# A change to a kernel

A Trainium2 kernel in raw Bass. Each change is traced through the code before it is run; then its result is given, and at the end why.

## The inputs

From the reference program:

~~~python
D_MODEL = 1024
BATCH = 1
SEQ = 256
DEPTH = 2
HEAD_DIM = 64
GROUP_W = D_MODEL // 4
MIX_W = 4 * GROUP_W
DIFF_HEADS = GROUP_W // HEAD_DIM
DIFF_QK_DIM = HEAD_DIM // 2
CONV_W = GROUP_W
CONV_KERNEL = 31
GMLP_HEADS = GROUP_W // HEAD_DIM
GMLP_W = GROUP_W
CHUNK = 128
FOX_HEADS = GROUP_W // HEAD_DIM
FOX_W = GROUP_W
D_FF = ((8 * D_MODEL // 3 + 127) // 128) * 128
Q_BLOCK = 128
N_MOD = 9
EPS = 1e-6
NEG_INF = -1e30
DIFF_Q0 = 0
DIFF_K0 = DIFF_Q0 + DIFF_HEADS * 2 * DIFF_QK_DIM
DIFF_V0 = DIFF_K0 + DIFF_HEADS * 2 * DIFF_QK_DIM
CONV0 = DIFF_V0 + DIFF_HEADS * HEAD_DIM
GMLP0 = CONV0 + 2 * CONV_W
FOX_Q0 = GMLP0 + 2 * GMLP_W
FOX_K0 = FOX_Q0 + FOX_W
FOX_V0 = FOX_K0 + FOX_W
FOX_F0 = FOX_V0 + FOX_W
IN_COLS = FOX_F0 + FOX_HEADS
HG_HEADS = 4
HG_DK = 128
HG_DV = 128
HG_WIDTH = HG_HEADS * HG_DK
HG_CHUNK = 64
AT_HEADS = 8
AT_KV_HEADS = 2
AT_HEAD_DIM = 64
AT_WIDTH = AT_HEADS * AT_HEAD_DIM
AT_KV_WIDTH = AT_KV_HEADS * AT_HEAD_DIM
WINDOW = 128
ATT_BLOCK = 128
def setup_inputs(seed=0):
    out = dict(first_inputs(seed))
    for name, value in second_inputs(seed + 1).items():
        if name != "x":
            out[name + "_2"] = value
    return out
def setup_inputs(seed=0):
    import zlib
    import numpy as np
    out = dict(_drawn_inputs(seed))
    spreads = {}
    factors = {'diff_qk_g': 5.321,
     'diff_out_g': 3.071,
     'conv_b': 4.621,
     'conv_norm_g': 3.65,
     'conv_norm_b': 8.0,
     'gmlp_norm_g': 7.01,
     'gmlp_norm_b': 8.0,
     'fox_qk_g': 8.0}
    for name, (base, spread) in spreads.items():
        noise = np.random.default_rng([zlib.crc32(name.encode()), seed]).standard_normal(out[name].shape)
        drawn = base * np.exp(spread * noise) if base else spread * noise
        out[name] = __import__('jax').numpy.asarray(drawn.astype(out[name].dtype))
    for name, factor in factors.items():
        out[name] = (out[name] * factor).astype(out[name].dtype)
    return out
~~~

## The kernel

This version passes the check below. Parts that the changes do not touch are left out, as marked.

~~~python
from contextlib import ExitStack
import concourse.bass as bass
from concourse import mybir
ALU = mybir.AluOpType
ACT = mybir.ActivationFunctionType
AX = mybir.AxisListType
F32 = mybir.dt.float32
F32R = mybir.dt.float32r
BF16 = mybir.dt.bfloat16
I32 = mybir.dt.int32
U8 = mybir.dt.uint8
P = 128
# ... lines 13 to 16 left out
LAM_INIT = (0.8 - 0.6, 0.8 - 0.6 * 0.7408182206817179)
# ... lines 18 to 23 left out
        self.eng, self.sem, self.k = eng, sem, 0
# ... lines 25 to 28 left out
def program(nc, x, c, ada_w, ada_b, norm_g, ffn1_w_in, ffn1_w_out, ffn2_w_in, ffn2_w_out, w_in, w_out,
# ... lines 30 to 33 left out
    LAYERS, D, NADA = ada_w.shape
    S = x.shape[1]
    KC = D // P
# ... lines 37 to 45 left out
    with ExitStack() as ctx:
# ... lines 47 to 58 left out
        gain = sb("gain", [P, D])
# ... lines 60 to 65 left out
        ident = sb("ident", [P, P])
# ... lines 67 to 76 left out
        prm = sb("prm", [P, 256])
        condT = sb("condT", [P, 3, KC])
        foxg = sb("foxg", [P, 4])
        diffg = sb("diffg", [P, 4])
        dog = sb("dog", [P, 2])
        fb = sb("fb", [4, 2])
        sinkb = sb("sinkb", [P, 16])
        lamb = sb("lamb", [P, 12])
        lbt = sb("lbt", [P, 6, 4])
        la = sb("la", [P, 2, 4])
        l1 = sb("l1", [P, 2, 4])
# ... lines 88 to 124 left out
        acc = c1(3072)
# ... lines 126 to 130 left out
        sel = c1(4, P)
        c1.at = ARENA - 1024
        wsT = c1(8, P)
        adaf = arena[:, 3072:9216].rearrange("p (a b) -> p a b", a=3)
        accg = arena[:, 9216:10240]
        adag = arena[:, 5120:6144]
        T0 = 3072 + 2048 + 5632
        wsn = arena[:, T0:T0 + 1024].rearrange("p (a b) -> p a b", a=8)
        lraw = arena[:, T0 + 1024:T0 + 1280].rearrange("p (a b) -> p a b", a=8)
        lprod = arena[:, T0 + 1280:T0 + 1408].rearrange("p (a b) -> p a b", a=4)
        iot = arena[:, T0 + 1408:T0 + 1664].bitcast(I32)
        dis0 = arena[:, T0 + 1664:T0 + 1792]
        stage = arena[:, T0 + 1792:T0 + 2048].rearrange("p (a b) -> p a b", a=2)
# ... lines 144 to 160 left out
        ps = ctx.enter_context(nc.psum_tensor("ps", [P, 8, 512], F32))
        ACC, PVB, XT, HT, MB = 2, 5, 6, 6, 7
        def sem(name):
            return ctx.enter_context(nc.semaphore(name))
        raw_loaded = [sem(f"raw_loaded{i}") for i in range(3)]
        hi_done, lo_done, unit_used = sem("hi_done"), sem("lo_done"), sem("unit_used")
        x_loaded, c_loaded, out_stored = sem("x_loaded"), sem("c_loaded"), sem("out_stored")
        stage_loaded, smalls_loaded = sem("stage_loaded"), sem("smalls_loaded")
        ada0_loaded = [sem(f"ada0_loaded{i}") for i in range(3)]
        ada0_used = sem("ada0_used")
        adag_loaded, adag_used = sem("adag_loaded"), sem("adag_used")
        adam_loaded = [sem(f"adam_loaded{i}") for i in range(2)]
        adam_used = sem("adam_used")
        acc_zeroed, acc_init, accg_init = sem("acc_zeroed"), sem("acc_init"), sem("accg_init")
        mod_summed, mod_read = sem("mod_summed"), sem("mod_read")
# ... lines 176 to 183 stand in the diff
        acc_done, h_ready, sq_ready, ysq_ready = sem("acc_done"), sem("h_ready"), sem("sq_ready"), sem("ysq_ready")
        xs_ready, xt_done, xh_ready, x_ready = sem("xs_ready"), sem("xt_done"), sem("xh_ready"), sem("x_ready")
        gu_ready, sig_ready = sem("gu_ready"), sem("sig_ready")
        prod_ready, h32_ready = sem("prod_ready"), sem("h32_ready")
        ht_done, hidh_ready, hid_ready = sem("ht_done"), sem("hidh_ready"), sem("hid_ready")
        diag_ready, diag_used = sem("diag_ready"), sem("diag_used")
        ms_ready, y_ready = sem("ms_ready"), sem("y_ready")
        z_copied = [sem("z_copied0"), sem("z_copied1")]
        mix_names = ("convsig", "conv_in", "conv_done", "foxqk_sq", "foxqk_r", "foxqk", "diffqk_sq", "diffqk",
# ... lines 193 to 195 left out
                     "sq", "lam", "sigm", "silu", "hz", "hz1", "hz2", "hz3", "hz4", "ld", "le", "lx", "lmm", "sunk", "esink",
                     "hpv", "hsq", "gates", "branch", "mixed", "mixh", "hcum", "taken", "hgs", "hfin", "att_read")
        s = {n: sem(n) for n in mix_names}
# ... lines 199 to 237 left out
        def acc_ready(eng, n, a):
            if a:
                eng.wait_ge(unit_used, LAST[n] + 4)
# ... lines 241 to 253 left out
        stage_rows = [
# ... lines 255 to 260 left out
        STAGES, STAGE_ROWS = len(stage_rows), (22, 124)
        CB, CG, CN, HLB, HGN, CW = 0, 4, 8, 12, 20, P
        def everywhere(a, n=P):
            return a.partition_broadcast(n)
        smalls = [(foxg[64 * r:64 * r + 64, :], fox_qk_g.rearrange("l t d -> d (l t)")) for r in range(2)]
# ... lines 266 to 275 left out
        SMALLS = len(smalls)
# ... lines 277 to 287 left out
        def _(sp):
            with nc.allow_non_contiguous_dma(reason="a thousand elements, one a partition"):
                sp.dma_start(condT[:, 0, :], c.rearrange("b (m p) -> p (b m)", p=P)).then_inc(c_loaded, 16)
# ... lines 291 to 303 left out
            for L in layers():
                for kind, j, k0 in parts(L.b):
                    n, l = L.sub(j), L.l
                    m = n + 1 if n < 5 else 0
                    if kind == "ffn":
# ... lines 309 to 319 left out
                        def tile_of(two, odd, t):
# ... lines 321 to 323 left out
                            src = ada_chunks[bass.ds(2 * two + ((m // 3) * KC + odd), 1), :,
# ... lines 325 to 327 left out
                        def group(i, two=None, odd=0):
# ... lines 329 to 338 left out
                            if n == 0 and two is not None:
                                sp.wait_ge(adag_used, 2 * two + (odd + 1))
                                sp.sem_inc(sp_waited, 1)
                                src = ada_chunks[bass.ds(2 * two + odd, 1), :, 2048:3072]
                                sp.dma_start(adag, src.rearrange("c p n -> p (c n)")).then_inc(adag_loaded, 16)
# ... lines 344 to 429 left out
        SUMS = (0, 4) + tuple(4 + 6 * i for i in range(1, 6))
        @block.tensor
        def _(pe):
# ... lines 433 to 438 left out
                pe.matmul(o, ah, wl, start=False, stop=False, **kw)
                return pe.matmul(o, ah, wh, start=False, stop=stop, **kw)
            def split_ready(L, k, i=0):
# ... lines 442 to 462 stand in the diff
                pe.wait_ge(mod_read, SUMS[m] + q)
                pe.matmul(ps[:, sumb(m), :], ones_row[:, :], acc[:, 512 * q:512 * q + 512], start=True,
                          stop=True).then_inc(mod_summed, 1)
            def gate0(q):
                if q == 0:
                    pe.wait_ge(adag_used, KC + 1)
                    pe.wait_ge(mod_read, SUMS[1] + 6)
                else:
                    pe.wait_ge(gate0_read, q)
                pe.matmul(ps[:, MB, :], ones_row[:, :], accg[:, 512 * q:512 * q + 512], start=True,
                          stop=True).then_inc(gate0_summed, 1)
            def turn_x(n, a, f):
# ... lines 475 to 477 left out
                for q in range(4):
                    ins = pe.transpose(ps[:, XT + f, q * P:q * P + P],
                                       xs[:, a, 512 * f + q * P:512 * f + q * P + P], ident[:, :])
                ins.then_inc(xt_done, 1)
            def ffn(L, n, j, k0):
                g0, m = L.ffn(j) * GROUPS, (n + 1 if n < 5 else 0)
                def gate_up(k, a, half, first=False):
                    wh, wl = as4(whi, k % 3), as4(wlo, k % 3)
                    t = slice(a * P, a * P + P)
                    if first:
                        pe.wait_ge(x_ready, 4 * n + 2 * a + half + 1)
                    for q in range(4):
                        kc = 4 * half + q
                        ins = tok3(ps[:, a, :], xh[:, kc, t], xl[:, kc, t], wh[:, q, :], wl[:, q, :],
                                   start=(kc == 0), stop=(kc == KC - 1))
                    return ins
                def turn_hid(g):
                    pe.wait_ge(h32_ready, 2 * (g0 + g) + 2)
                    for f in range(2):
                        for a in range(2):
                            ins = pe.transpose(ps[:, HT, f * S + a * P:f * S + a * P + P],
                                               hid32[:, a, f * P:f * P + P], ident[:, :])
                    ins.then_inc(ht_done, 1)
                def down(k, a, fs=(0, 1), last=False):
                    wh, wl = as2(whi, k % 3), as2(wlo, k % 3)
                    t = slice(a * P, a * P + P)
                    for f in fs:
# ... lines 505 to 507 left out
                        for b in range(2):
                            ins = tok3(ps[:, ACC + 2 * a + b, :], ah, al,
# ... lines 510 to 515 stand in the diff
                gate_up(k0, 0, 0, True)
                turn_x(n, 1, 0)
# ... lines 518 to 528 stand in the diff
                    ki = 0 if isinstance(i, int) else i
                    between = sums or (lambda q: None)
                    split_ready(L, k + 2, ki)
                    pe.wait_ge(h32_ready, 2 * (g0 + g) + 1)
                    gate_up(k + 2, 0, 0)
                    between(0)
                    pe.wait_ge(h32_ready, 2 * (g0 + g) + 2)
                    gate_up(k + 2, 1, 0).then_inc(unit_used, 1)
# ... lines 537 to 539 left out
                    gate_up(k + 3, 0, 1).then_inc(gu_ready, 1)
                    between(2)
                    gate_up(k + 3, 1, 1).then_inc(unit_used, 1)
# ... lines 543 to 549 left out
                    down(k + 4, 1).then_inc(unit_used, 1)
# ... lines 551 to 563 left out
                down(k, 1, (1,)).then_inc(unit_used, 1)
                down(k + 1, 1, last=True).then_inc(unit_used, 1)
# ... lines 566 to 621 left out
            def first_units(L, n, k0):
# ... lines 623 to 630 left out
                token_unit(n, k0, 0, 1).then_inc(unit_used, 1)
                token_unit(n, k0, 1, 1).then_inc(unit_used, 1)
# ... lines 633 to 653 left out
            def mix1(L, n, j, k0):
# ... lines 655 to 769 left out
                project(2, 1).then_inc(unit_used, 1)
                project(3, 1).then_inc(unit_used, 1)
            def mix0(L, n, j, k0):
# ... lines 773 to 857 left out
                project(0, 1).then_inc(unit_used, 1)
                modulation(m, 1)
                project(1, 1).then_inc(unit_used, 1)
# ... lines 861 to 864 left out
                project(2, 1).then_inc(unit_used, 1)
# ... lines 866 to 869 left out
                project(3, 1).then_inc(unit_used, 1)
            for L in layers():
                for kind, j, k0 in parts(L.b):
                    (ffn if kind == "ffn" else mix1 if L.b else mix0)(L, L.sub(j), j, k0)
# ... lines 874 to 893 stand in the diff
                if L.b == 0 and unit_form(L, k) == "F":
                    act.activation(as8(whi, k % 3)[:, :, 0:4], as8(raw, k % 3)[:, :, 0:4],
                                   ACT.Copy).then_inc(hi_done, 1)
                else:
                    act.activation(whi[:, k % 3, :], raw[:, k % 3, :], ACT.Copy).then_inc(hi_done, 1)
            def used(L, k, i=0):
                act.wait_ge(unit_used, L.unit(k, i) + 4)
# ... lines 901 to 913 left out
            def upper_x(n, a, f):
                act.wait_ge(xt_done, 4 * n + 2 * a + f + 1)
                act.activation(xh[:, 4 * f:4 * f + 4, a * P:a * P + P],
                               ps[:, XT + f, :].rearrange("p (c t) -> p c t", c=4), ACT.Copy).then_inc(xh_ready, 1)
# ... lines 918 to 939 left out
            def first():
                act.wait_ge(x_loaded, 16)
                for a in range(2):
                    for f in range(2):
                        if a:
# ... lines 945 to 954 stand in the diff
                    for f in range(2):
                        upper_x(0, a, f)
            def summed(m, q):
                act.wait_ge(mod_summed, SUMS[m] + q + 1)
                if q < 2:
                    act.activation(shift[:, 512 * q:512 * q + 512], ps[:, sumb(m), :], ACT.Copy).then_inc(mod_read, 1)
                else:
                    act.activation(gate[:, m % 2, 512 * (q - 4):512 * (q - 4) + 512], ps[:, sumb(m), :], ACT.Copy,
                                   scale=1.0 if m % 3 == 1 else 0.5).then_inc(mod_read, 1)
            def gate0(q):
                act.wait_ge(gate0_summed, q + 1)
                act.activation(gate[:, 0, 512 * q:512 * q + 512], ps[:, MB, :], ACT.Copy,
                               scale=0.5).then_inc(gate0_read, 1)
            def ffn(L, n, j, k0):
                g0, m = L.ffn(j) * GROUPS, (n + 1 if n < 5 else 0)
                def sigmoid(g, a, k=0, i=0):
                    if a:
                        act.wait_ge(unit_used, L.unit(k, i) + 4)
# ... lines 973 to 975 left out
                def upper(g):
                    act.wait_ge(ht_done, g0 + g + 1)
                    if isinstance(g, int) and g == GROUPS - 1:
                        act.activation(lasth, ps[:, HT, :].rearrange("p (c t) -> p c t", c=4),
                                       ACT.Copy).then_inc(hidh_ready, 1)
                    else:
# ... lines 982 to 987 stand in the diff
                with act.Fori(0, GROUPS - 3) as i:
                    hi(L, k0 + 4, i)
# ... lines 990 to 1000 left out
                upper(g)
                hi(L, k + 5)
# ... lines 1003 to 1008 stand in the diff
                hi(L, k + 7)
                if n == 0:
                    gate0(0)
# ... lines 1012 to 1017 stand in the diff
                    hi(L, k + 9)
                upper(g + 2)
            def rs(st, e, y, ms):
                act.wait_ge(ms_ready, e + 1)
                st(act.activation(y, ms, ACT.Ln, bias=epsc[:, 0:1]))
                act.activation(y, y, ACT.Exp, scale=-0.5).then_inc(y_ready, 1)
            def copied(L, i):
                act.wait_ge(z_copied[L.b], L.l * NZ[L.b] + i + 1)
            def softmax(L, a, tile, sink=False):
                act.wait_ge(s["nmax"], seq(L, ROUNDS, a + 1))
                for qb in range(2):
                    for h in range(4):
                        seg = tile[:, h, P:3 * P] if qb else tile[:, h, 0:P]
                        c = 4 * qb + h
                        ins = act.activation(seg, seg, ACT.Exp, bias=nmx[:, c:c + 1], accum_out=ssum[:, c:c + 1])
                if sink:
                    ins = act.activation(sinke[:, :], sinke[:, :], ACT.Exp)
                ins.then_inc(s["probs"], 1)
            def turned_out(L, t, pt):
# ... lines 1037 to 1039 left out
                act.activation(pt, turned, ACT.Copy).then_inc(s["pt"], 1)
            def xo(a, b):
                return xh[:, a:b, :].rearrange("p c t -> p (c t)")
            def mix1(L, n, j, k0):
                l = L.l
                def copy(i):
                    used(L, k0 + i)
                    act.activation(z_dest(i), ps[:, i % 2, :] if i == 8 else ps[:, i % 2, :].rearrange("p (a b) -> p a b", a=2),
                                   ACT.Copy).then_inc(z_copied[1], 1)
                def decay(n):
# ... lines 1050 to 1054 left out
                    act.activation(e[:, :, b:2 * b], up, ACT.Exp).then_inc(s["le"], 1)
                def mixed(half):
                    act.wait_ge(s["branch"], 2 * l + half + 1)
                    c = 4 - 4 * half
                    for p in range(2):
                        act.activation(xo(c + 2 * p, c + 2 * p + 2), u8h[half][:, 512 * p:512 * p + 512],
                                       ACT.Copy).then_inc(s["mixh"], 1)
# ... lines 1062 to 1074 left out
                act.activation(u8h[0], u8h[0], ACT.Ln, bias=ones_col[:, 0:1]).then_inc(s["hz4"], 1)
# ... lines 1076 to 1085 left out
                act.activation(sq8h[0], sq8h[0], ACT.Ln, bias=ones_col[:, 0:1]).then_inc(s["hz4"], 1)
# ... lines 1087 to 1117 left out
                act.activation(hidh[:, :, :].rearrange("p f t -> p (f t)"), ps[:, 5, :], ACT.Copy).then_inc(s["outh"], 1)
# ... lines 1119 to 1157 left out
            def mix0(L, n, j, k0):
# ... lines 1159 to 1179 left out
                act.activation(w, w, ACT.Ln, bias=ones_col[0:4, 0:1]).then_inc(s["fl"], 1)
# ... lines 1181 to 1213 left out
                act.activation(xo(4, 6), zt["gu"], ACT.Copy).then_inc(s["outh"], 1)
# ... lines 1215 to 1220 left out
                act.activation(xo(0, 2), s0f[:, 1024:1536], ACT.Copy).then_inc(s["outh"], 1)
                act.wait_ge(diag_used, TAPS * (l + 1))
                for ch in range(2):
                    act.activation(zt["ca"][:, ch * S:ch * S + S], ps[:, PVB, ch * S:ch * S + S], ACT.Identity,
                                   bias=prm[:, CB + 2 * l + ch:CB + 2 * l + ch + 1]).then_inc(s["conv_done"], 1)
# ... lines 1226 to 1231 left out
                act.activation(xo(6, 8), ps[:, PVB, :], ACT.Copy).then_inc(s["outh"], 1)
# ... lines 1233 to 1238 left out
                act.activation(xo(2, 4), zt["ca"], ACT.Copy).then_inc(s["outh"], 1)
# ... lines 1240 to 1251 left out
        def _(dve):
            tt, ts, stt = dve.tensor_tensor, dve.tensor_scalar, dve.scalar_tensor_tensor
            st = Steps(dve, dve_step)
            dve.drain().then_inc(lo_done, 3)
            dve.memset(ones_d[:, :], 1.0 / D)
            dve.memset(ones_128[:, :], 1.0 / P)
            dve.memset(ones_col[:, :], 1.0)
# ... lines 1259 to 1264 stand in the diff
            st(dve.memset(blk32[:, :], 0.0))
            for g in range(4):
                dve.memset(blk32[32 * g:32 * g + 32, 32 * g:32 * g + 32], 1.0 / 32)
            dve.memset(la[:, 0, :], NEG)
            st(dve.memset(l1[:, 0, :], 0.0))
            def root(w, low, high, eps):
                m, y, t = w[:, 0:1], w[:, 1:2], w[:, 2:3]
                st(stt(m, low, eps, high, ALU.add, ALU.add))
                ts(y.bitcast(I32), m.bitcast(I32), -0.5, MAGIC, ALU.mult, ALU.add)
                st(ts(w[:, 3:4], m, -0.5, None, ALU.mult))
                for _ in range(3):
                    st(stt(t, y, y, w[:, 3:4], ALU.mult, ALU.mult))
                    st(stt(y, t, 1.5, y, ALU.add, ALU.mult))
                return y
            dve.wait_ge(consts_ready, 1)
            tri, gt = nrm[:, 0, 0:P], nrm[:, 1, 0:P]
            st(ts(tri, dis0, 0.0, None, ALU.is_le))
            st(ts(gt, dis0, 0.0, None, ALU.is_lt))
# ... lines 1283 to 1285 left out
            ts(hmask[:, 0, :], xf, 0.0, None, ALU.is_equal)
            st(tt(xf, xf, gt, ALU.mult))
            for n in range(1, 8):
# ... lines 1289 to 1298 stand in the diff
                    if k:
# ... lines 1300 to 1344 stand in the diff
                    a = [as8(t, k % 3)[:, :, 0:4] for t in (wlo, raw, whi)]
                else:
                    a = [t[:, k % 3, :] for t in (wlo, raw, whi)]
                tt(a[0], a[1], a[2].bitcast(F32), ALU.subtract).then_inc(lo_done, 1)
            def used(L, k, i=0):
                dve.wait_ge(unit_used, L.unit(k, i) + 4)
            def newton(st, e, ms, y, t, r):
                dve.wait_ge(y_ready, e + 1)
                st(tt(t, y, y, ALU.mult))
                st(stt(t, ms, EPS, t, ALU.add, ALU.mult))
                st(ts(t, t, -0.5, 1.5, ALU.mult, ALU.add))
                st(tt(r, y, t, ALU.mult))
            def residual(n, a, f):
# ... lines 1358 to 1362 left out
                tt(d, d, rtmp[:, f, :], ALU.add).then_inc(h_ready, 1)
# ... lines 1364 to 1371 left out
            def post_residual(n, a, f, y):
                d = h[:, a, 512 * f:512 * f + 512]
                stt(d, rtmp[:, f, :], y, d, ALU.mult, ALU.add).then_inc(h_ready, 1)
# ... lines 1375 to 1387 left out
            def scale_x(n, a, f):
# ... lines 1389 to 1391 left out
                if n < 6:
                    st(stt(o, h[:, a, c], r, gain[:, c], ALU.mult, ALU.mult))
                    tt(o, o, shift[:, c], ALU.add).then_inc(xs_ready, 1)
                else:
                    dve.wait_ge(gain_loaded, 16 * (n + 1))
                    stt(o, h[:, a, c], r, gain[:, c], ALU.mult, ALU.mult).then_inc(xs_ready, 1)
            def lower_x(n, a, f):
                dve.wait_ge(xh_ready, 4 * n + 2 * a + f + 1)
                d = xh[:, 4 * f:4 * f + 4, a * P:a * P + P]
                tt(xl[:, 4 * f:4 * f + 4, a * P:a * P + P], ps[:, XT + f, :].rearrange("p (c t) -> p c t", c=4),
                   d.bitcast(F32), ALU.subtract).then_inc(x_ready, 1)
            def boundary(n, L, k0):
# ... lines 1404 to 1408 left out
                if n < 6:
                    dve.wait_ge(mod_read, SUMS[n] + 6)
# ... lines 1411 to 1418 left out
                norm_root(n, 1)
                scale_x(n, 1, 0)
                scale_x(n, 1, 1)
# ... lines 1422 to 1440 stand in the diff
                for a in range(2):
                    for f in range(2):
                        lower_x(0, a, f)
            def ada(m, q, two=0):
# ... lines 1445 to 1449 left out
                seg = acc[:, 1024 * (q % 3):1024 * (q % 3) + 1024]
                scalar = condT[:, 2, bass.ds(k, 1)]
                stt(seg, adam[:, at, :], scalar, seg, ALU.mult, ALU.add).then_inc(adam_used, 1)
            def ada_gate(k):
                dve.wait_ge(adag_loaded, 16 * k + 16)
                dve.wait_ge(accg_init, 16)
                dve.wait_ge(adag_used, k + 1)
                stt(accg, adag, condT[:, 2, bass.ds(k, 1)], accg, ALU.mult, ALU.add).then_inc(adag_used, 1)
            def ffn(L, n, j, k0):
# ... lines 1459 to 1464 left out
                def lower(g):
                    dve.wait_ge(hidh_ready, g0 + g + 1)
                    if isinstance(g, int) and g == GROUPS - 1:
                        tt(lastl, ps[:, HT, :].rearrange("p (c t) -> p c t", c=4), lasth.bitcast(F32),
                           ALU.subtract).then_inc(hid_ready, 1)
                    else:
                        tt(hidl[:, :, :].rearrange("p f t -> p (f t)"), ps[:, HT, :],
                           hidh[:, :, :].bitcast(F32).rearrange("p f t -> p (f t)"), ALU.subtract).then_inc(hid_ready, 1)
# ... lines 1473 to 1492 left out
                if m:
                    with dve.Fori(0, KC // 2) as two:
# ... lines 1495 to 1506 left out
                    summed(m, 2)
                product(g + 1, 1)
# ... lines 1509 to 1517 stand in the diff
                if n < SUBS - 1:
                    lo(L, k + 9)
# ... lines 1520 to 1523 left out
            def logits(L, st, a, tile, mask, scale, g=None):
                dve.wait_ge(s["scores"], seq(L, ROUNDS, a + 1))
                stt(tile[:, :, 0:P], sc0, scale, mask[:, 0:P].unsqueeze(1).to_broadcast([P, 4, P]), ALU.mult, ALU.add)
                stt(tile[:, :, P:3 * P], sc1, scale, mask[:, P:3 * P].unsqueeze(1).to_broadcast([P, 4, 2 * P]),
                    ALU.mult, ALU.add).then_inc(s["scores_read"], 1)
                dve.wait_ge(s["scores_read"], seq(L, ROUNDS, a + 1))
                if g is not None:
                    for h in range(4):
                        ins = stt(tile[:, h, :], dist[:, :], -(2.0 ** -(4 * g + h + 1)), tile[:, h, :], ALU.mult, ALU.add)
                    st(ins)
                dve.tensor_reduce(mx[:, 0:4], tile[:, :, 0:P], AX.X, ALU.max)
# ... lines 1535 to 1540 left out
                ts(nmx[:, :], mx[:, :], -1.0, None, ALU.mult).then_inc(s["nmax"], 1)
# ... lines 1542 to 1550 left out
            def rest_out(L, n, c0, c1, src):
                dve.wait_ge(s["outh"], seq(L, OUTS, n))
                tt(xl[:, c0:c1, :].rearrange("p c t -> p (c t)"), src,
                   xh[:, c0:c1, :].bitcast(F32).rearrange("p c t -> p (c t)"), ALU.subtract).then_inc(s["o"], 1)
# ... lines 1555 to 1563 left out
            def mix1(L, n, j, k0):
# ... lines 1565 to 1571 left out
                def spans(n):
# ... lines 1573 to 1576 left out
                    tt(e[:, :, 0:w], hc[:, :, 0:w], hc[:, :, b - 1:b].to_broadcast([P, 1024 // (2 * b), w]),
                       ALU.subtract).then_inc(s["ld"], 1)
# ... lines 1579 to 1590 left out
                def gated(q):
# ... lines 1592 to 1599 left out
                    else:
# ... lines 1601 to 1603 left out
                        tt(u8h[q % 2], u8h[q % 2], sq8h[q % 2], ALU.add).then_inc(s["branch"], 1)
                def mixed(half):
                    c = 4 - 4 * half
                    for p in range(2):
                        dve.wait_ge(s["mixh"], 4 * l + 2 * half + p + 1)
                        o = slice(c + 2 * p, c + 2 * p + 2)
                        tt(xl[:, o, :].rearrange("p c t -> p (c t)"), u8h[half][:, 512 * p:512 * p + 512],
                           xh[:, o, :].bitcast(F32).rearrange("p c t -> p (c t)"), ALU.subtract).then_inc(s["mixed"], 1)
# ... lines 1612 to 1620 left out
                tt(u8h[0], u8h[1], hf, ALU.subtract).then_inc(s["hz1"], 1)
# ... lines 1622 to 1711 left out
            def mix0(L, n, j, k0):
# ... lines 1713 to 1756 left out
                tt(v, v, ngb[:, 1, l:l + 1, :].to_broadcast([P, 2, 256]), ALU.add).then_inc(s["gv"], 1)
# ... lines 1758 to 1761 left out
                ts(f, f, fb[0:4, l:l + 1], None, ALU.add).then_inc(s["fx"], 1)
# ... lines 1763 to 1766 left out
                st(dve.drain())
                st(dve.tensor_tensor_scan(gcum[0:4, 0, P:S], ones_row[0:4, :], f[:, P:S], gcum[0:4, 0, P - 1:P],
                                          ALU.mult, ALU.add))
                ts(gcum[0:4, 1, :], gcum[0:4, 0, :], -1.0, None, ALU.mult).then_inc(s["foxcum"], 1)
# ... lines 1771 to 1803 left out
                tt(s0f, s0f, s1f, ALU.subtract).then_inc(s["pnorm"], 1)
# ... lines 1805 to 1829 left out
                stt(ca2, mean, -4.0, ca2, ALU.mult, ALU.add).then_inc(s["craw"], 1)
# ... lines 1831 to 1852 left out
        @block.gpsimd
        def _(pool):
            st = Steps(pool, pool_step)
# ... lines 1856 to 1867 stand in the diff
            st(pool.memset(amask[:, :], 0.0))
            for at in (0, 2 * P):
                st(pool.affine_select(out=amask[:, at:at + P], in_=amask[:, at:at + P], compare_op=ALU.is_ge,
                                      fill=NEG, base=0, pattern=[[-1, P]], channel_multiplier=1))
            st(pool.iota(iot[:, 0:P], pattern=[[-1, P]], base=0, channel_multiplier=1))
            st(pool.tensor_copy(dis0, iot[:, 0:P]))
# ... lines 1874 to 1879 stand in the diff
                st(pool.memset(acc[:, :], 0.0))
                pool.dma_start(acc[0:1, :], ada_b[m // 3:m // 3 + 1, 3072 * (m % 3):3072 * (m % 3) + 3072]
                               ).then_inc(acc_init, 16)
            def next_gain(n):
# ... lines 1884 to 1886 left out
                src = norm_gains_2[l, 2 * j:2 * j + 1] if b else norm_g[l, j:j + 1]
                pool.dma_start(gain[:, :], src.rearrange("o d -> (o d)").partition_broadcast(P)
                               ).then_inc(gain_loaded, 16)
                if b:
                    pool.dma_start(gate[:, m % 2, :],
                                   norm_gains_2[l, 2 * j + 1:2 * j + 2].rearrange("o d -> (o d)").partition_broadcast(P)
                                   ).then_inc(gate_loaded, 16)
            def diagonals(l):
                for d in range(TAPS):
# ... lines 1896 to 1899 left out
                    pool.tensor_scalar(diag[d % RING], ident[:, :], w, 0.0, ALU.mult, ALU.add).then_inc(diag_ready, 1)
            def late_consts():
# ... lines 1902 to 1910 left out
                pool.drain().then_inc(consts2_ready, 1)
# ... lines 1912 to 1940 left out
~~~

## The check

Each version is built for the chip and then run in the instruction-level simulator with its race detector on. The run must end, and the outputs must be finite and agree with the reference within bounds. A version can fail by a data race, a semaphore race, a deadlock, NaN or inf, wrong values, a read of memory that it has not written, or a refusal by the build. The simulator fills memory that was never written with NaN and refuses most reads of bytes that still belong to an earlier tile.

## Change 1, to the kernel above

~~~diff
--- before.py
+++ after.py
@@ -176,8 +176,7 @@
         gate0_summed, gate0_read = sem("gate0_summed"), sem("gate0_read")
         gain_loaded, gate_loaded = sem("gain_loaded"), sem("gate_loaded")
         consts_ready, consts2_ready, dconsts_ready = sem("consts_ready"), sem("consts2_ready"), sem("dconsts_ready")
-        stage_turned, prm_ready, cond_ready = sem("stage_turned"), sem("prm_ready"), sem("cond_ready")
-        ws_turned = sem("ws_turned")
+        ones_ready, setup_turned, setup_kept = sem("ones_ready"), sem("setup_turned"), sem("setup_kept")
         dve_step, pe_step, act_step, pool_step = sem("dve_step"), sem("pe_step"), sem("act_step"), sem("pool_step")
         sp_waited, pool_waited, dve_waited = sem("sp_waited"), sem("pool_waited"), sem("dve_waited")
         act_setup = sem("act_setup")
@@ -442,21 +441,19 @@
                 pe.wait_ge(lo_done, L.unit(k, i) + 4)
             st = Steps(pe, pe_step)
             pe.drain().then_inc(unit_used, 3)
-            pe.wait_ge(consts_ready, 1)
-            pe.wait_ge(stage_loaded, STAGES * 16)
-            for t, n in enumerate(STAGE_ROWS):
-                ins = pe.transpose(ps[:, 7, t * P:t * P + n], stage[0:n, t, :], ident[0:n, 0:n])
-            ins.then_inc(stage_turned, 1)
-            pe.wait_ge(smalls_loaded, SMALLS * 16)
-            for i in range(8):
-                ins = pe.transpose(ps[:, 4 + i // 4, (i % 4) * P:(i % 4) * P + P], wsn[:, i, :], ident[:, :])
-                if i % 4 == 3:
-                    ins.then_inc(ws_turned, 1)
-            pe.wait_ge(dconsts_ready, 1)
-            pe.wait_ge(ada0_used, KC)
-            for q in range(4):
+            pe.wait_ge(ones_ready, 1)
+            for i, q in enumerate((2, 3, 0, 1)):
+                pe.wait_ge(ada0_used, KC + i)
                 pe.matmul(ps[:, q, :], ones_row[:, :], acc[:, 512 * q:512 * q + 512], start=True,
                           stop=True).then_inc(mod_summed, 1)
+            def turn_setup():
+                pe.wait_ge(stage_loaded, STAGES * 16)
+                pe.wait_ge(smalls_loaded, SMALLS * 16)
+                for t, n in enumerate(STAGE_ROWS):
+                    pe.transpose(ps[:, 3, t * P:t * P + n], stage[0:n, t, :], ident[0:n, 0:n])
+                for i in range(8):
+                    ins = pe.transpose(ps[:, 4 + i // 4, (i % 4) * P:(i % 4) * P + P], wsn[:, i, :], ident[:, :])
+                ins.then_inc(setup_turned, 1)
             def modulation(m, q):
                 if q == 0:
                     pe.wait_ge(adam_used, 24 * m + 2)
@@ -510,6 +507,8 @@
                                        wh[:, f, 512 * b:512 * b + 512], wl[:, f, 512 * b:512 * b + 512],
                                        skip_group_check=True)
                     return ins
+                if n == 0:
+                    pe.wait_ge(consts_ready, 1)
                 turn_x(n, 0, 0)
                 turn_x(n, 0, 1)
                 split_ready(L, k0)
@@ -518,11 +517,15 @@
                 split_ready(L, k0 + 1)
                 gate_up(k0 + 1, 0, 1, True).then_inc(gu_ready, 1)
                 turn_x(n, 1, 1)
+                if n == 0:
+                    turn_setup()
+                gate_up(k0, 1, 0, True).then_inc(unit_used, 1)
+                gate_up(k0 + 1, 1, 1, True).then_inc(unit_used, 1)
+                if n == 0:
+                    pe.wait_ge(setup_kept, 1)
                 for b in range(4):
                     pe.matmul(ps[:, ACC + b, :], zerow[:, 0:P], zerow[:, :], start=True, stop=True,
                               skip_group_check=True)
-                gate_up(k0, 1, 0, True).then_inc(unit_used, 1)
-                gate_up(k0 + 1, 1, 1, True).then_inc(unit_used, 1)
                 def group(i, k, g, sums=None, last=False):
                     if not isinstance(i, int):
                         k, g = k0, i
@@ -874,20 +877,28 @@
         @block.scalar
         def _(act):
             act.dma_start(h[:, :, :], x.rearrange("b (a p) d -> p (b a) d", p=P)).then_inc(x_loaded, 16)
-            for dst, src in stage_rows:
-                act.dma_start(dst, src).then_inc(stage_loaded, 16)
-            with nc.allow_non_contiguous_dma(reason="a few hundred parameters, an element a partition"):
-                for dst, src in smalls:
-                    act.dma_start(dst, src).then_inc(smalls_loaded, 16)
             st = Steps(act, act_step)
             act.wait_ge(c_loaded, 16)
             act.activation(condT[:, 1, :], condT[:, 0, :], ACT.Sigmoid).then_inc(act_setup, 1)
-            act.wait_ge(s["lam"], 1)
-            act.activation(lamb[:, 4:8], lamb[:, 0:4], ACT.Exp).then_inc(act_setup, 1)
-            act.wait_ge(s["lam"], 2)
-            act.activation(lbt[:, 2:4, :], lbt[:, 0:2, :], ACT.Exp).then_inc(act_setup, 1)
-            act.wait_ge(s["lam"], 3)
-            act.activation(lbt[:, 5, :], lbt[:, 4, :], ACT.Ln).then_inc(act_setup, 1)
+            def setup_loads():
+                for dst, src in stage_rows:
+                    act.dma_start(dst, src).then_inc(stage_loaded, 16)
+                with nc.allow_non_contiguous_dma(reason="a few hundred parameters, an element a partition"):
+                    for dst, src in smalls:
+                        act.dma_start(dst, src).then_inc(smalls_loaded, 16)
+            def setup_kept_out():
+                act.wait_ge(setup_turned, 1)
+                for t, n in enumerate(STAGE_ROWS):
+                    act.activation(prm[:, t * P:t * P + n], ps[:, 3, t * P:t * P + n], ACT.Copy)
+                act.activation(wsT[:, :, :].rearrange("p h t -> p (h t)"),
+                               ps[:, 4:6, :].rearrange("p b n -> p (b n)"), ACT.Copy).then_inc(setup_kept, 1)
+            def setup_exps():
+                act.wait_ge(s["lam"], 1)
+                act.activation(lamb[:, 4:8], lamb[:, 0:4], ACT.Exp)
+                act.activation(lbt[:, 2:4, :], lbt[:, 0:2, :], ACT.Exp).then_inc(act_setup, 1)
+            def setup_log():
+                act.wait_ge(s["lam"], 2)
+                act.activation(lbt[:, 5, :], lbt[:, 4, :], ACT.Ln).then_inc(act_setup, 1)
             def hi(L, k, i=0):
                 act.wait_ge(raw_loaded[k % 3], LOADED * L.turn(k, i) + LOADED)
                 act.wait_ge(unit_used, L.unit(k, i) + 1)
@@ -945,10 +956,11 @@
                             act.wait_ge(sq_ready, f + 1)
                         act.activation(junk[:, f, :], h[:, a, 512 * f:512 * f + 512], ACT.Square, scale=1.0 / 32,
                                        accum_out=ssq[:, 2 * a + f:2 * a + f + 1]).then_inc(sq_ready, 1)
+                setup_loads()
                 L = layers()[0]
                 hi(L, 0)
                 for q in range(2):
-                    act.wait_ge(mod_summed, q + 1)
+                    act.wait_ge(mod_summed, q + 3)
                     act.activation(shift[:, 512 * q:512 * q + 512], ps[:, q, :], ACT.Copy).then_inc(mod_read, 1)
                 hi(L, 1)
                 for a in range(2):
@@ -982,6 +994,8 @@
                         act.activation(hidh[:, :, :].rearrange("p f t -> p (f t)"), ps[:, HT, :],
                                        ACT.Copy).then_inc(hidh_ready, 1)
                 hi(L, k0 + 2)
+                if n == 0:
+                    setup_kept_out()
                 sigmoid(0, 0)
                 sigmoid(0, 1, k0 + 1)
                 hi(L, k0 + 3)
@@ -1003,6 +1017,8 @@
                 sigmoid(g + 1, 0)
                 sigmoid(g + 1, 1, k + 3)
                 hi(L, k + 6)
+                if n == 0:
+                    setup_exps()
                 if m:
                     summed(m, 4)
                     summed(m, 5)
@@ -1012,6 +1028,8 @@
                     gate0(1)
                 upper(g + 1)
                 hi(L, k + 8)
+                if n == 0:
+                    setup_log()
                 sigmoid(g + 2, 0)
                 sigmoid(g + 2, 1, k + 6)
                 if n < SUBS - 1:
@@ -1259,6 +1277,7 @@
             dve.memset(ones_row[:, :], 1.0)
             dve.memset(epsc[:, :], EPS)
             dve.memset(zerow[:, :], 0.0)
+            dve.drain().then_inc(ones_ready, 1)
             st(dve.memset(blk64[:, :], 0.0))
             for g in range(2):
                 dve.memset(blk64[64 * g:64 * g + 64, 64 * g:64 * g + 64], 1.0 / 64)
@@ -1289,10 +1308,6 @@
                 b = 1 << (n - 1)
                 st(ts(ge, xf, float(b), None, ALU.is_ge))
                 st(stt(hmask[:, n, :], xf, float(2 * b), ge, ALU.is_lt, ALU.mult))
-            dve.wait_ge(stage_turned, 1)
-            for t, n in enumerate(STAGE_ROWS):
-                ins = dve.tensor_copy(prm[:, t * P:t * P + n], ps[:, 7, t * P:t * P + n])
-            ins.then_inc(prm_ready, 1)
             def ada_first(ks):
                 for k in ks:
                     dve.wait_ge(ada0_loaded[k % 3], 16 * (k // 3 + 1))
@@ -1300,45 +1315,45 @@
                         dve.wait_ge(ada0_used, k)
                     else:
                         dve.wait_ge(acc_init, 16)
-                    stt(acc[:, 0:2048], adaf[:, k % 3], condT[:, 2, k:k + 1], acc[:, 0:2048], ALU.mult,
-                        ALU.add).then_inc(ada0_used, 1)
+                    for c in [slice(0, 2048)] if k < KC - 1 else [slice(512 * q, 512 * q + 512) for q in (2, 3, 0, 1)]:
+                        stt(acc[:, c], adaf[:, k % 3, c], condT[:, 2, k:k + 1], acc[:, c], ALU.mult,
+                            ALU.add).then_inc(ada0_used, 1)
             dve.wait_ge(act_setup, 1)
             st(tt(condT[:, 2, :], condT[:, 1, :], condT[:, 0, :], ALU.mult))
-            ada_first(range(3))
-            for b in range(2):
-                dve.wait_ge(ws_turned, b + 1)
-                tt(wsT[:, 4 * b:4 * b + 4, :], ps[:, 4 + b, :].rearrange("p (h t) -> p h t", h=4),
-                   tri.unsqueeze(1).to_broadcast([P, 4, P]), ALU.mult)
-            ada_first(range(3, 4))
-            dve.wait_ge(smalls_loaded, SMALLS * 16)
-            lv = lraw[:, :, :].rearrange("p (a b) d -> p a b d", b=2)
-            st(tt(lprod[:, :, :], lv[:, :, 0, :], lv[:, :, 1, :], ALU.mult))
-            dve.tensor_reduce(lamb[:, 0:4], lprod[:, :, :], AX.X, ALU.add).then_inc(s["lam"], 1)
-            dve.wait_ge(act_setup, 2)
-            for l in range(LAYERS):
-                st(tt(lamb[:, 8 + l:9 + l], lamb[:, 4 + 2 * l:5 + 2 * l], lamb[:, 5 + 2 * l:6 + 2 * l], ALU.subtract))
-                st(ts(lamb[:, 8 + l:9 + l], lamb[:, 8 + l:9 + l], LAM_INIT[l], None, ALU.add))
-                st(ts(dog[:, l:l + 1], dog[:, l:l + 1], 1.0 - LAM_INIT[l], None, ALU.mult))
-                st(ts(foxg[:, 2 * l:2 * l + 1], foxg[:, 2 * l:2 * l + 1], 0.125, None, ALU.mult))
-            b0, b1 = prm[:, HLB:HLB + 4], prm[:, HLB + 4:HLB + 8]
-            st(tt(lbt[:, 4, :], b0, b1, ALU.max))
-            st(tt(lbt[:, 0, :], b0, lbt[:, 4, :], ALU.subtract))
-            tt(lbt[:, 1, :], b1, lbt[:, 4, :], ALU.subtract).then_inc(s["lam"], 1)
-            dve.wait_ge(act_setup, 3)
-            tt(lbt[:, 4, :], lbt[:, 2, :], lbt[:, 3, :], ALU.add).then_inc(s["lam"], 1)
-            dve.wait_ge(act_setup, 4)
-            tt(la[:, 1, :], lbt[:, 1, :], lbt[:, 5, :], ALU.subtract)
-            tt(l1[:, 1, :], lbt[:, 0, :], lbt[:, 5, :], ALU.subtract).then_inc(dconsts_ready, 1)
-            dve.wait_ge(dconsts_ready, 1)
+            ada_first(range(4))
             for a in range(2):
                 dve.wait_ge(sq_ready, 2 * a + 2)
                 root(rstat[:, a, :], ssq[:, 2 * a:2 * a + 1], ssq[:, 2 * a + 1:2 * a + 2], EPS)
-            tt(sel[0:4, :, :], ident[0:4, 0:4].unsqueeze(2).to_broadcast([4, 4, P]),
-               ident[0:4, 0:4].unsqueeze(2).to_broadcast([4, 4, P]), ALU.mult)
             ada_first(range(4, KC))
-            dve.wait_ge(ada0_used, KC)
+            dve.wait_ge(ada0_used, KC + 3)
             dve.drain().then_inc(adam_used, 2)
             dve.drain().then_inc(adag_used, 1)
+            def setup_sums():
+                dve.wait_ge(smalls_loaded, SMALLS * 16)
+                dve.wait_ge(setup_kept, 1)
+                lv = lraw[:, :, :].rearrange("p (a b) d -> p a b d", b=2)
+                b0, b1 = prm[:, HLB:HLB + 4], prm[:, HLB + 4:HLB + 8]
+                tt(lprod[:, :, :], lv[:, :, 0, :], lv[:, :, 1, :], ALU.mult)
+                st(tt(lbt[:, 4, :], b0, b1, ALU.max))
+                dve.tensor_reduce(lamb[:, 0:4], lprod[:, :, :], AX.X, ALU.add)
+                tt(lbt[:, 0, :], b0, lbt[:, 4, :], ALU.subtract)
+                tt(lbt[:, 1, :], b1, lbt[:, 4, :], ALU.subtract).then_inc(s["lam"], 1)
+                tt(wsT[:, :, :], wsT[:, :, :], tri.unsqueeze(1).to_broadcast([P, 8, P]), ALU.mult)
+                for l in range(LAYERS):
+                    ts(dog[:, l:l + 1], dog[:, l:l + 1], 1.0 - LAM_INIT[l], None, ALU.mult)
+                    ts(foxg[:, 2 * l:2 * l + 1], foxg[:, 2 * l:2 * l + 1], 0.125, None, ALU.mult)
+                tt(sel[0:4, :, :], ident[0:4, 0:4].unsqueeze(2).to_broadcast([4, 4, P]),
+                   ident[0:4, 0:4].unsqueeze(2).to_broadcast([4, 4, P]), ALU.mult)
+            def setup_bounds():
+                dve.wait_ge(act_setup, 2)
+                tt(lbt[:, 4, :], lbt[:, 2, :], lbt[:, 3, :], ALU.add).then_inc(s["lam"], 1)
+                for l in range(LAYERS):
+                    st(tt(lamb[:, 8 + l:9 + l], lamb[:, 4 + 2 * l:5 + 2 * l], lamb[:, 5 + 2 * l:6 + 2 * l], ALU.subtract))
+                    st(ts(lamb[:, 8 + l:9 + l], lamb[:, 8 + l:9 + l], LAM_INIT[l], None, ALU.add))
+            def setup_logs():
+                dve.wait_ge(act_setup, 3)
+                tt(la[:, 1, :], lbt[:, 1, :], lbt[:, 5, :], ALU.subtract)
+                tt(l1[:, 1, :], lbt[:, 0, :], lbt[:, 5, :], ALU.subtract).then_inc(dconsts_ready, 1)
             def lo(L, k, i=0):
                 dve.wait_ge(hi_done, L.unit(k, i) + 1)
                 if L.b == 0 and unit_form(L, k) == "F":
@@ -1422,19 +1437,19 @@
                 lower_x(n, 1, 0)
                 lower_x(n, 1, 1)
             def summed(m, q):
-                dve.wait_ge(mod_summed, SUMS[m] + q + 1)
+                dve.wait_ge(mod_summed, SUMS[m] + q + 1 if m else q - 1)
                 if q == 2:
                     dve.wait_ge(gain_loaded, 16 * (m + 1))
                 c = slice(512 * (q - 2), 512 * (q - 2) + 512)
                 stt(gain[:, c], ps[:, sumb(m) if m else q, :], 1.0, gain[:, c], ALU.add, ALU.mult).then_inc(mod_read, 1)
             def first():
                 L = layers()[0]
-                lo(L, 0)
                 summed(0, 2)
                 summed(0, 3)
                 dve.wait_ge(mod_read, 4)
                 scale_x(0, 0, 0)
                 scale_x(0, 0, 1)
+                lo(L, 0)
                 scale_x(0, 1, 0)
                 scale_x(0, 1, 1)
                 lo(L, 1)
@@ -1509,9 +1524,15 @@
                 if m:
                     summed(m, 3)
                 lo(L, k + 6)
+                if n == 0:
+                    setup_sums()
                 lo(L, k + 7)
                 lower(g + 1)
+                if n == 0:
+                    setup_bounds()
                 lo(L, k + 8)
+                if n == 0:
+                    setup_logs()
                 product(g + 2, 0)
                 product(g + 2, 1)
                 lower(g + 2)
@@ -1856,12 +1877,8 @@
             def until(sem_, value):
                 pool.wait_ge(sem_, value)
                 pool.sem_inc(pool_waited, 1)
-            st(pool.memset(acc[:, :], 0.0))
-            st(pool.memset(accg, 0.0))
+            st(pool.memset(acc[:, 0:2048], 0.0))
             pool.dma_start(acc[0:1, 0:2048], ada_b[0:1, 0:2048]).then_inc(acc_init, 16)
-            pool.dma_start(accg[0:1, :], ada_b[0:1, 2048:3072]).then_inc(accg_init, 16)
-            pool.dma_start(gain[:, :], norm_g[0, 0:1].rearrange("o d -> (o d)").partition_broadcast(P)
-                           ).then_inc(gain_loaded, 16)
             st(pool.memset(ident[:, :], 0.0))
             st(pool.affine_select(out=ident[:, :], in_=ident[:, :], compare_op=ALU.not_equal, fill=1.0, base=0,
                                   pattern=[[-1, P]], channel_multiplier=1))
@@ -1874,6 +1891,10 @@
             st(pool.iota(iot[:, 0:P], pattern=[[0, P]], base=0, channel_multiplier=1))
             st(pool.iota(iot[:, P:2 * P], pattern=[[1, P]], base=0, channel_multiplier=0))
             pool.drain().then_inc(consts_ready, 1)
+            pool.dma_start(gain[:, :], norm_g[0, 0:1].rearrange("o d -> (o d)").partition_broadcast(P)
+                           ).then_inc(gain_loaded, 16)
+            st(pool.memset(accg, 0.0))
+            pool.dma_start(accg[0:1, :], ada_b[0:1, 2048:3072]).then_inc(accg_init, 16)
             def start_sums(n):
                 m = n + 1
                 pool.wait_ge(mod_summed, SUMS[m])
~~~

### Trace

1. The hunks in order.
 - Semaphores: `stage_turned`, `prm_ready`, `cond_ready`, `ws_turned` go; `ones_ready`, `setup_turned`, `setup_kept` come. That is one fewer.
 - PE start: four sum matmuls over `acc`, columns in order 2, 3, 0, 1, into banks 2, 3, 0, 1. `turn_setup` uses banks 3, 4, 5.
 - PE `ffn`: `consts_ready` wait, `turn_setup`, two `gate_up` calls moved ahead of the zeroing of banks 2 to 5, and a `setup_kept` wait.
 - ACT: parameter loads moved into `first`; new `setup_kept_out`, `setup_exps`, `setup_log`; shift waits become 3 and 4.
 - DVE: `ones_ready` drain; last `ada_first` trip split in four; setup split into `setup_sums`, `setup_bounds`, `setup_logs`; `summed(0, q)` waits `q - 1`; `lo(L, 0)` moves down.
 - Pool: `acc` memset narrowed to 2048; `accg` and the gain load move behind `consts_ready`.

2. `ada0_used`. Trips k = 0 to 6 give 7. Trip 7 waits 7, then gives 8, 9, 10, 11 for columns q = 2, 3, 0, 1. PE waits `KC + i` = 8, 9, 10, 11 in that same order, so each matmul reads a finished segment. Only DVE increments this semaphore. k = 7 reads `adaf` slot 1, columns 5120:7168, which overlaps `adag` 5120:6144. Could the `adag` load come too early? SP waits `adag_used` 1, given by a drain behind `dve.wait_ge(ada0_used, KC + 3)`, that is 11. That closes it.

3. `mod_summed`. PE gives 1 for bank 2, 2 for bank 3, 3 for bank 0, 4 for bank 1. The conditional in `SUMS[m] + q + 1 if m else q - 1` covers the whole sum, so `summed(0, 2)` waits 1 and `summed(0, 3)` waits 2. ACT waits `q + 3` = 3 and 4 for banks 0 and 1. Reader and writer are on different banks at each moment. Two DVE and two ACT increments make `mod_read` 4, which DVE waits for in full. `SUMS[1]` stays 4, so later counts hold.

4. Operands of the early matmuls. `ones_row` is memset before `dve.drain().then_inc(ones_ready, 1)`. `zerow` is also before it. `acc` columns 0:2048 are memset, row 0 is loaded, and k = 0 waits `acc_init`. Columns 2048:3072 of `acc` are no longer cleared at the start; the later `start_sums` path memsets all of `acc` before using them. `ident` is first read in `turn_x`, now behind `consts_ready`.

5. `accg` and gain. The `accg` memset goes through `st`, and then its DMA gives `accg_init`; `ada_gate` waits 16. `summed(0, 2)` waits `gain_loaded` 16 before touching `gain`. Both moves are covered.

6. PSUM reuse by `turn_setup`. Bank 3 was read by DVE in `summed(0, 3)`, before every `scale_x`; the transposes come after `turn_x(n, 1, 1)`, whose `xs` data DVE writes later than that read. The lines with the `xs_ready` wait are left out. Banks 4 and 5 have no earlier user in the printed lines. The fp32 transposes fill 22 and 124 columns at offsets 0 and 128, and ACT copies exactly those. `ps[:, 4:6, :]` is 1024 contiguous fp32, fully written, and `wsT` is 1024 wide. The Trainium skill, on advanced engine details, says one instruction may read several PSUM banks.

7. Could zeroing collide with ACT's copies? ACT reads banks 3, 4, 5 and gives `setup_kept` on its last copy. ScalarE is a strict FIFO, as the Trainium skill states for PSUM and its queues, and the completion of the last covers the two `prm` copies. PE waits `setup_kept` before `zerow` matmuls write banks 2 to 5. Meanwhile the moved `gate_up` calls write bank 1, whose last reader, the ACT shift copy, precedes `upper_x` and so `x_ready`. No overlap.

8. Does the swap hurt later sublayers? With n > 0 the zeroing comes after two more matmul groups, still before any `down`. The previous readers of banks 2 to 5 face a later write than before, so the swap only adds slack.

9. Deadlock at the start of `ffn` 0. `hi(L, k0 + 2)` needs `unit_used` 3, given by the drain. ACT then waits `setup_turned`; PE needs only x blocks, `hi`/`lo` of units 0 and 1, and loads ACT has issued. PE gives unit_used 4 and 5 before waiting `setup_kept`. The move of `gate_up` ahead is not even needed for ACT to reach `setup_kept`. No cycle. In `first`, `lo(L, 0)` follows two `scale_x`; ACT's shift copies do not wait on it.

10. Deadlock at the tail. ACT order: `hi(k+6)`, exps (lam 1), sums 4 and 5, `hi(k+7)`, `gate0`, `upper(g+1)`, `hi(k+8)`, log (lam 2). DVE order: `lo(k+6)`, `setup_sums` (lam 1), `lo(k+7)`, `lower(g+1)`, `setup_bounds` (act_setup 2, lam 2), `lo(k+8)`, `setup_logs` (act_setup 3). Each wait's giver sits before any wait that depends on it: `hi(k+6)` is ahead of exps, lam 1 is ahead of `lo(k+7)`, lam 2 is ahead of `lo(k+8)`, and `hi(k+8)` is ahead of the log. `summed(m, 3)` is before `setup_sums`, so PE can give sums 4 and 5. The chain unwinds.

11. Values in the setup functions. `lprod` is followed by `st(lbt[:, 4])`, whose wait also covers the earlier DVE write. The reduction and `lbt[:, 0]` precede `lbt[:, 1]`, which carries lam 1; ACT then reads both. ACT gives act_setup 2 on the second exp, covering `lamb[:, 4:8]`. `lbt[:, 4]` is rewritten only after its DVE readers. `LAM_INIT` is added after the subtraction through `st`, as before. The mask multiply covers all 8 blocks of `wsT`, matching two former halves of 4. `dog` and `foxg` follow `smalls_loaded`.

12. Lifetimes. From T0 = 10752: `wsn` to 11776, `lraw` to 12032, `lprod` to 12160, `dis0` to 12544, `stage` to 12800. None meets `adaf`, which ends at 9216, or `accg`, which ends at 10240. If `sel` overlaps `wsn`, its write comes after `setup_kept`, hence after PE's read. The new exposure is `tri = nrm[:, 0, 0:P]`, now read near the end of `ffn` 0. The printed `ffn` lines write no `nrm`; its allocation and part of the products are left out.

13. Who else waits on `dconsts_ready` or the removed names? `dconsts_ready` now arrives at the end of `ffn` 0. A Pool wait on it before `start_sums(0)` would hang, but `diagonals` and `late_consts` are left out in part, and no printed line shows such a wait. `wsT`, `sel`, `la` and `l1` serve the mixers, behind later DVE increments.

14. Weighing. No fault follows from the printed lines. The riskiest new access is the reuse of banks 3 to 5 for setup transposes in front of the zeroing; `pe.wait_ge(setup_kept, 1)` closes it. The residual risks are `nrm` or the arena being reused in `ffn` 0, and an unseen early wait on `dconsts_ready`. The forecast is that the version passes.

Verdict before the run: it passes the check (chance of passing: 79 in 100).

### Result

The version passed the check. It also gave the right result on a Trainium2 chip.

## Why change 1 passed

A near version deadlocked:

~~~text
DeadlockException: Deadlock detected!
simulate(): machine quiescent with 20 timeline(s) still parked — deadlock:
  core 0 I-11410: parked on SemWait { wait: SyncWait { sync_type: semaphore, id: 103, ant_name: Some("hi_done"), wait_mode: sem_ge_imm, wait_value: Some(32), wait_reg: None }, receive_overhead_ns: 7 }
  core 0 I-14333: parked on SemWait { wait: SyncWait { sync_type: semaphore, id: 123, ant_name: Some("mod_summed"), wait_mode: sem_ge_imm, wait_value: Some(10), wait_reg: None }, receive_overhead_ns: 35 }
[cut]
~~~

From that version to this one:

~~~diff
--- before.py
+++ after.py
@@ -897,4 +897,5 @@
                 act.activation(lamb[:, 4:8], lamb[:, 0:4], ACT.Exp)
                 act.activation(lbt[:, 2:4, :], lbt[:, 0:2, :], ACT.Exp).then_inc(act_setup, 1)
+            def setup_log():
                 act.wait_ge(s["lam"], 2)
                 act.activation(lbt[:, 5, :], lbt[:, 4, :], ACT.Ln).then_inc(act_setup, 1)
@@ -1028,4 +1029,6 @@
                 upper(g + 1)
                 hi(L, k + 8)
+                if n == 0:
+                    setup_log()
                 sigmoid(g + 2, 0)
                 sigmoid(g + 2, 1, k + 6)
~~~

The easiest break is the handshake between ACT and DVE in the tail of the first `ffn`. DVE issues `lo(L, k + 7)` before `setup_bounds`, whose `lbt[:, 4, :]` sum gives the second increment of `s["lam"]`. `lo` waits `hi_done` at `L.unit(k, i) + 1`, so ACT must have passed `hi(L, k + 7)`.

In the near version the wait `act.wait_ge(s["lam"], 2)` stood inside `setup_exps`, ahead of `hi(L, k + 7)`. ACT waited for `setup_bounds`, DVE waited in `lo(L, k + 7)` for ACT: a cycle. The message fits: `hi_done` at 32 is the wait for unit 31, likely DVE's `lo(L, k + 7)`. The wait for `mod_summed` 10 is likely Pool's `start_sums(1)`, since `SUMS[2]` is 10, and then only a victim. ACT's own park is not in the printed part.

This version has `def setup_log():`, called after `hi(L, k + 8)`. ACT gives the `hi_done` for k + 7 and k + 8 first, DVE passes `lo(L, k + 7)` and reaches `setup_bounds`, and the log runs. The deciding rule, read from the code, is that an in-order queue must not wait for an increment that its partner issues only after a wait on this queue's later instruction. The message confirms the stall.

The trace in hindsight. The forecast was right. Step 10 decided it: it listed both queues' tail order and placed the giver of each `lam` value ahead of the waits that depend on it, which is exactly the point where the near version broke. Step 6 left the `xs_ready` wait to omitted lines, step 12 left `nrm` and part of the products open, and step 13 left unseen waiters on `dconsts_ready`. The pass settles for the simulator's run that none of these gives a race, a hang or a wrong value; the chip run gave the right result too.

To carry over. When setup work is threaded into two engines' steady queues, write both queues side by side and check, for each new wait, that its giver on the other engine does not sit behind a wait for something this engine issues later.
